# A change to a kernel

A Trainium2 kernel in raw Bass for eight cores. Each change is traced through the code before it is run; then its result is given, and at the end why.

## The reference

~~~python
import math
import jax, jax.numpy as jnp
from jax import lax
import numpy as np
D_MODEL = 1024
BATCH = 4
SEQ = 4096
DEPTH = 1
MLA_HEADS = 8
MLA_Q_RANK = 256
MLA_KV_RANK = 128
MLA_NOPE = 64
MLA_ROPE = 32
MLA_V = 64
SWA_Q_HEADS = 16
SWA_KV_HEADS = 2
SWA_HEAD = 64
WINDOW = 128
BLOCK = 128
REL_BUCKETS = 32
REL_MAX_DIST = 128
D_FF = 4 * D_MODEL
ROPE_THETA = 10000.0
EPS = 1e-6
IN_SIZES = (MLA_Q_RANK, MLA_KV_RANK, MLA_ROPE,
            SWA_Q_HEADS * SWA_HEAD, SWA_KV_HEADS * SWA_HEAD, SWA_KV_HEADS * SWA_HEAD,
            D_MODEL, D_MODEL)
D_IN = sum(IN_SIZES)
kernel_name = "hybrid_mla_swa_gated_adaln_block"
def rmsnorm(x, g):
    xf = x.astype(jnp.float32)
    y = xf * lax.rsqrt(jnp.mean(xf * xf, axis=-1, keepdims=True) + EPS)
    return (y * g.astype(jnp.float32)).astype(x.dtype)
def modulate(h, shift, scale):
    return h * (1 + scale[:, None, :]) + shift[:, None, :]
def apply_rope(t, pos):
    half = t.shape[-1] // 2
    inv = ROPE_THETA ** (-jnp.arange(half, dtype=jnp.float32) / half)
    ang = pos.astype(jnp.float32)[..., None] * inv
    cos = jnp.cos(ang)[:, :, None, :]
    sin = jnp.sin(ang)[:, :, None, :]
    t1 = t[..., :half].astype(jnp.float32)
    t2 = t[..., half:].astype(jnp.float32)
    return jnp.concatenate([t1 * cos - t2 * sin, t1 * sin + t2 * cos], axis=-1).astype(t.dtype)
def rel_bucket(rel):
    n = jnp.maximum(rel, 0)
    max_exact = REL_BUCKETS // 2
    nf = jnp.maximum(n, 1).astype(jnp.float32)
    large = max_exact + (jnp.log(nf / max_exact) / math.log(REL_MAX_DIST / max_exact)
                         * (REL_BUCKETS - max_exact)).astype(jnp.int32)
    large = jnp.minimum(large, REL_BUCKETS - 1)
    return jnp.where(n < max_exact, n, large)
def mla_attention(q_lat, kv_lat, k_rope_raw, pos, g_q, g_kv, w_uq, w_ukv):
    B, S, _ = q_lat.shape
    q = jnp.einsum('bsr,rhd->bshd', rmsnorm(q_lat, g_q), w_uq)
    q_nope = q[..., :MLA_NOPE]
    q_pe = apply_rope(q[..., MLA_NOPE:], pos)
    kv = jnp.einsum('bsr,rhd->bshd', rmsnorm(kv_lat, g_kv), w_ukv)
    k_nope = kv[..., :MLA_NOPE]
    v = kv[..., MLA_NOPE:]
    k_pe = apply_rope(k_rope_raw[:, :, None, :], pos)[:, :, 0, :]
    scale = (MLA_NOPE + MLA_ROPE) ** -0.5
    nblk = S // BLOCK
    qn = q_nope.reshape(B, nblk, BLOCK, MLA_HEADS, MLA_NOPE).transpose(1, 0, 2, 3, 4)
    qp = q_pe.reshape(B, nblk, BLOCK, MLA_HEADS, MLA_ROPE).transpose(1, 0, 2, 3, 4)
    k_idx = jnp.arange(S)
    def one_block(args):
        i, qn_i, qp_i = args
        s = (jnp.einsum('bqhd,bkhd->bhqk', qn_i, k_nope)
             + jnp.einsum('bqhd,bkd->bhqk', qp_i, k_pe)).astype(jnp.float32) * scale
        q_idx = i * BLOCK + jnp.arange(BLOCK)
        mask = k_idx[None, :] <= q_idx[:, None]
        s = jnp.where(mask[None, None], s, -jnp.inf)
        p = jax.nn.softmax(s, axis=-1).astype(v.dtype)
        return jnp.einsum('bhqk,bkhd->bqhd', p, v)
    out = lax.map(one_block, (jnp.arange(nblk), qn, qp))
    return out.transpose(1, 0, 2, 3, 4).reshape(B, S, MLA_HEADS * MLA_V)
def swa_attention(q, k, v, pos, sinks, rel_bias):
    B, S = q.shape[0], q.shape[1]
    nblk = S // BLOCK
    G = SWA_Q_HEADS // SWA_KV_HEADS
    qb = q.reshape(B, nblk, BLOCK, SWA_KV_HEADS, G, SWA_HEAD)
    def band(t):
        tb = t.reshape((B, nblk, BLOCK) + t.shape[2:])
        pad = [(0, 0), (1, 0)] + [(0, 0)] * (tb.ndim - 2)
        prev = jnp.pad(tb, pad)[:, :-1]
        return jnp.concatenate([prev, tb], axis=2)
    kb, vb = band(k), band(v)
    s = jnp.einsum('bnqhgd,bnkhd->bnhgqk', qb, kb).astype(jnp.float32) * (SWA_HEAD ** -0.5)
    pq = pos.reshape(B, nblk, BLOCK)
    pk = band(pos)
    bucket = rel_bucket(pq[..., :, None] - pk[..., None, :])
    bias = rel_bias[:, bucket]
    bias = bias.reshape((SWA_KV_HEADS, G) + bias.shape[1:]).transpose(2, 3, 0, 1, 4, 5)
    s = s + bias.astype(jnp.float32)
    a = jnp.arange(BLOCK)[:, None]
    b = jnp.arange(2 * BLOCK)[None, :]
    dist = BLOCK + a - b
    band_ok = (dist >= 0) & (dist < WINDOW)
    blk = jnp.arange(nblk)[:, None, None]
    k_ok = (blk * BLOCK - BLOCK + b[None]) >= 0
    mask = band_ok[None] & k_ok
    s = jnp.where(mask[None, :, None, None], s, -jnp.inf)
    sink = jnp.broadcast_to(
        sinks.reshape(SWA_KV_HEADS, G)[None, None, :, :, None, None].astype(jnp.float32),
        s.shape[:-1] + (1,))
    p = jax.nn.softmax(jnp.concatenate([s, sink], axis=-1), axis=-1)[..., :-1]
    out = jnp.einsum('bnhgqk,bnkhd->bnqhgd', p.astype(vb.dtype), vb)
    return out.reshape(B, S, SWA_Q_HEADS * SWA_HEAD)
def setup_inputs(seed: int = 0) -> dict:
    key = jax.random.key(seed)
    ks = jax.random.split(key, 24)
    f32 = jnp.float32
    nrm = lambda k, shape, s: jax.random.normal(k, shape, f32) * s
    x = jax.random.normal(ks[0], (BATCH, SEQ, D_MODEL), f32)
    c = jax.random.normal(ks[1], (BATCH, D_MODEL), f32)
    start = jax.random.randint(ks[2], (BATCH, 1), 0, 1024, dtype=jnp.int32)
    positions = start + jnp.arange(SEQ, dtype=jnp.int32)[None, :]
    return {
        "x": x,
        "c": c,
        "positions": positions,
        "rel_bias": nrm(ks[3], (SWA_Q_HEADS, REL_BUCKETS), 0.5),
        "ada_w": nrm(ks[4], (DEPTH, D_MODEL, 6 * D_MODEL), 0.5 * D_MODEL ** -0.5),
        "ada_b": nrm(ks[5], (DEPTH, 6 * D_MODEL), 0.02),
        "ln_mix_g": 1.0 + nrm(ks[6], (DEPTH, D_MODEL), 0.01),
        "w_in": nrm(ks[7], (DEPTH, D_MODEL, D_IN), D_MODEL ** -0.5),
        "b_gate": nrm(ks[8], (DEPTH, 2 * D_MODEL), 0.02),
        "mla_q_norm_g": 1.0 + nrm(ks[9], (DEPTH, MLA_Q_RANK), 0.01),
        "mla_kv_norm_g": 1.0 + nrm(ks[10], (DEPTH, MLA_KV_RANK), 0.01),
        "w_uq": nrm(ks[11], (DEPTH, MLA_Q_RANK, MLA_HEADS, MLA_NOPE + MLA_ROPE), MLA_Q_RANK ** -0.5),
        "w_ukv": nrm(ks[12], (DEPTH, MLA_KV_RANK, MLA_HEADS, MLA_NOPE + MLA_V), MLA_KV_RANK ** -0.5),
        "swa_sinks": nrm(ks[13], (DEPTH, SWA_Q_HEADS), 0.5),
        "w_o_mla": nrm(ks[14], (DEPTH, MLA_HEADS * MLA_V, D_MODEL), (MLA_HEADS * MLA_V) ** -0.5),
        "w_o_swa": nrm(ks[15], (DEPTH, SWA_Q_HEADS * SWA_HEAD, D_MODEL), (SWA_Q_HEADS * SWA_HEAD) ** -0.5),
        "w_o": nrm(ks[16], (DEPTH, D_MODEL, D_MODEL), D_MODEL ** -0.5),
        "ln_mlp_g": 1.0 + nrm(ks[17], (DEPTH, D_MODEL), 0.01),
        "w_ff1": nrm(ks[18], (DEPTH, D_MODEL, D_FF), D_MODEL ** -0.5),
        "w_ff2": nrm(ks[19], (DEPTH, D_FF, D_MODEL), D_FF ** -0.5),
        "ln_final_g": 1.0 + nrm(ks[20], (D_MODEL,), 0.01),
    }
def reference(x, c, positions, rel_bias, ada_w, ada_b, ln_mix_g, w_in, b_gate,
              mla_q_norm_g, mla_kv_norm_g, w_uq, w_ukv, swa_sinks, w_o_mla, w_o_swa, w_o,
              ln_mlp_g, w_ff1, w_ff2, ln_final_g):
    B, S, D = x.shape
    HQ, HKV = SWA_Q_HEADS, SWA_KV_HEADS
    bounds = []
    acc = 0
    for sz in IN_SIZES[:-1]:
        acc += sz
        bounds.append(acc)
    for l in range(DEPTH):
        mod = jax.nn.silu(c) @ ada_w[l] + ada_b[l]
        sh1, sc1, ga1, sh2, sc2, ga2 = jnp.split(mod, 6, axis=-1)
        h = modulate(rmsnorm(x, ln_mix_g[l]), sh1, sc1)
        proj = h @ w_in[l]
        q_lat, kv_lat, k_rope, q_s, k_s, v_s, gl_a, gl_b = jnp.split(proj, bounds, axis=-1)
        y_mla = mla_attention(q_lat, kv_lat, k_rope, positions,
                              mla_q_norm_g[l], mla_kv_norm_g[l], w_uq[l], w_ukv[l])
        y_swa = swa_attention(q_s.reshape(B, S, HQ, SWA_HEAD),
                              k_s.reshape(B, S, HKV, SWA_HEAD),
                              v_s.reshape(B, S, HKV, SWA_HEAD),
                              positions, swa_sinks[l], rel_bias)
        g_a = jax.nn.sigmoid(gl_a + b_gate[l, :D])
        g_b = jax.nn.sigmoid(gl_b + b_gate[l, D:])
        merged = g_a * (y_mla @ w_o_mla[l]) + g_b * (y_swa @ w_o_swa[l])
        x = x + ga1[:, None, :] * (merged @ w_o[l])
        h = modulate(rmsnorm(x, ln_mlp_g[l]), sh2, sc2)
        u = jnp.square(jax.nn.relu(h @ w_ff1[l]))
        x = x + ga2[:, None, :] * (u @ w_ff2[l])
    return rmsnorm(x, ln_final_g)
~~~

## The kernel

This version passes the check below. Parts that the changes do not touch are left out, as marked.

~~~python
import math
from contextlib import ExitStack
import numpy as np
import concourse.bass as bass
import concourse.mybir as mybir
from concourse.bass_utils import run_bass_kernel_spmd
F32 = mybir.dt.float32
BF16 = mybir.dt.bfloat16
I32 = mybir.dt.int32
AF = mybir.ActivationFunctionType
ALU = mybir.AluOpType
D = 1024
S_LEN = 4096
T = 2048
# ... lines 15 to 24 left out
class Sched:
# ... lines 26 to 197 left out
    def _filter(self, e, evs):
        best = {}
        for (key, val) in evs:
            if key[0] == "eng":
                src = key[1]
# ... lines 203 to 219 left out
    def op(self, e, fn, reads=(), writes=(), sig=True, cost=0.5):
        if self.cap is not None:
            self.cap.append((self.op, (e, fn), {"reads": reads, "writes": writes, "sig": sig}, e, tuple(reads),
                             tuple(writes), sig, cost, 0))
            return
        waits = self._deps(e, reads, writes)
        if not sig:
            self.pending[e][0].extend(reads)
            self.pending[e][1].extend(writes)
            self.prog[e].append((waits, fn, None))
            return
        if self.cnt[e] >= EPOCH:
            self.epoch[e] += 1
            self.cnt[e] = 0
        self.cnt[e] += 1
        key = ("eng", e, self.epoch[e])
        ev = (key, self.cnt[e])
        pr, pw = self.pending[e]
        self._commit(ev, list(reads) + pr, list(writes) + pw)
        self.pending[e] = ([], [])
        self.prog[e].append((waits, fn, (key, 1)))
    def dma(self, e, out, in_, semkey, reads=(), writes=(), group=False, **kw):
        if self.cap is not None:
            nb = out.size() * (2 if out.dtype == BF16 else 4)
            self.cap.append((self.dma, (e, out, in_, semkey), dict(kw, reads=reads, writes=writes, group=group), e,
                             tuple(reads), tuple(writes), True, 0.9 if e == "pool" else 0.05, nb))
            return
        key = ("dma", semkey)
        if group:
            waits = [w for w in self._deps(e, reads, writes) if w[0] != key]
        else:
            waits = self._deps(e, reads, writes)
            prev = self.dma_cnt.get(key, 0)
            if prev > 0 and self.seen[e].get(key, -1) < prev and all(w[0] != key for w in waits):
                waits.append((key, prev))
                self.seen[e][key] = prev
        self.dma_cnt[key] = self.dma_cnt.get(key, 0) + 16
        ev = (key, self.dma_cnt[key])
        if group:
            self.seen[e].pop(key, None)
        self._commit(ev, reads, writes)
        def fn(eng, out=out, in_=in_, kw=kw):
            return eng.dma_start(out=out, in_=in_, **kw)
        self.prog[e].append((waits, fn, (key, 16)))
# ... lines 264 to 309 left out
class Arena:
    def __init__(self, base, limit, plan=None):
        self.base = base
# ... lines 313 to 315 left out
    def alloc(self, nbytes, p0, p1, names=""):
        nbytes = (nbytes + 63) // 64 * 64
        i = len(self.reqs)
        self.reqs.append((nbytes, p0, p1))
        if self.plan is None:
            return self.base
        assert self.plan["reqs"][i] == (nbytes, p0, p1), "allocation sequence changed between passes"
        off = self.plan["offs"][i]
        if names:
            self.sched.region(off, nbytes, names.split())
        return off
# ... lines 327 to 345 left out
    def solve(self):
        idx = range(len(self.reqs))
        R = self.reqs
# ... lines 349 to 360 left out
def build_program(plan=None):
    nc = bass.Bass("TRN2", target_bir_lowering=False)
    def din(name, shape, dt=F32):
        return nc.dram_tensor(name, list(shape), dt, kind="ExternalInput").ap()
    xo_d = din("xo", [D, T])
    xs_d = din("xs", [D, T])
# ... lines 367 to 388 left out
    scr_d = nc.dram_tensor("scr", [16, 384], F32).ap()
    with ExitStack() as st:
        S = Sched(nc, st)
        ARENA_BYTES = 207 * 1024
        arena = st.enter_context(nc.sbuf_tensor("arena", [128, ARENA_BYTES // 2], BF16))
        psum_all = st.enter_context(nc.psum_tensor("psb", [128, 4096], F32))
        A = Arena(0, ARENA_BYTES, plan)
        A.sched = S
        S.live = plan is not None
        def V(off, dt, nelem, shape=None, parts=(0, 128)):
            esz = 2 if dt == BF16 else 4
            v = arena[parts[0]:parts[1], off // 2:(off + nelem * esz) // 2]
            if dt != BF16:
                v = v.bitcast(dt)
            if shape is not None:
                names = " ".join("d%d" % i for i in range(len(shape)))
                kw = {"d%d" % i: shape[i] for i in range(len(shape))}
                v = v.rearrange("p (%s) -> p %s" % (names, names), **kw)
            return v
        def PS(i):
            return psum_all[:, 512 * i:512 * i + 512]
# ... lines 410 to 420 left out
        def mm(out, lhsT, rhs, start, stop, R, Wr, sig=None):
            if sig is None:
                sig = stop
            S.op("pe", lambda e: e.matmul(out, lhsT=lhsT, rhs=rhs, start=start, stop=stop),
                 reads=R, writes=Wr, sig=sig,
                 cost=cost_of("pe", out, lhsT))
        def act(out, in_, func, R, Wr, **kw):
            S.op("act", lambda e: e.activation(out=out, in_=in_, func=func, **kw), reads=R, writes=Wr,
                 cost=cost_of("act", out))
        def tt(eng, out, in0, in1, op, R, Wr):
            S.op(eng, lambda e: e.tensor_tensor(out=out, in0=in0, in1=in1, op=op), reads=R, writes=Wr,
                 cost=cost_of(eng, out, in0, in1))
        def ts(eng, out, in0, s1, s2, op0, op1, R, Wr):
            if s2 is None:
                S.op(eng, lambda e: e.tensor_scalar(out=out, in0=in0, scalar1=s1, scalar2=None, op0=op0),
                     reads=R, writes=Wr, cost=cost_of(eng, out, in0))
            else:
                S.op(eng, lambda e: e.tensor_scalar(out=out, in0=in0, scalar1=s1, scalar2=s2, op0=op0, op1=op1),
                     reads=R, writes=Wr, cost=cost_of(eng, out, in0))
        def stt(out, in0, scalar, in1, op0, op1, R, Wr):
            S.op("dve", lambda e: e.scalar_tensor_tensor(out=out, in0=in0, scalar=scalar, in1=in1, op0=op0, op1=op1),
                 reads=R, writes=Wr, cost=cost_of("dve", out, in0, in1))
        def cp(eng, out, in_, R, Wr):
            S.op(eng, lambda e: e.tensor_copy(out=out, in_=in_), reads=R, writes=Wr, cost=cost_of(eng, out, in_))
# ... lines 445 to 465 left out
        gm1 = cons(F32, 8)
# ... lines 467 to 481 left out
        sh1 = modT[:, 0:8]
# ... lines 483 to 486 left out
        S.dma("sp", cT, ct_d, "c0", writes=["cT"])
        S.dma("sp", small, small_d, "c3", writes=["small"])
# ... lines 489 to 491 left out
        for tg in range(4):
            S.dma("sp", posi[32 * tg:32 * tg + 32, :],
                  pos_d[:, RW * tg:RW * tg + RW].partition_broadcast(32), "c10", writes=["posi"], group=True)
        S.dma("sp", adab, adab_d, "c1", writes=["adab"])
        S.dma("sp", gains, gains_d, "c2", writes=["gains"])
# ... lines 497 to 502 left out
        S.dma("sp", wkvxf, kc_src(win_d, 0, QC + KVC), "wkvx", writes=["wkvxf"])
        S.dma("sp", hv, hv_d, "c4", writes=["hv"])
        S.dma("sp", relT[0:32, :], relT_d, "c5", writes=["relT"])
        S.dma("sp", eoh[0:32, :], eoh_d, "c6", writes=["eoh"])
        for gg in range(2):
            S.dma("sp", esink[64 * gg:64 * gg + 64, :], sinks_d[:, 8 * gg:8 * gg + 8].partition_broadcast(64), "c8",
                  writes=["esink"], group=True)
        o_ada0 = A.alloc(4 * 8192, 0, 0, "ada0")
        ada0 = [V(o_ada0 + i * 8192, BF16, 8 * 512, [8, 512]) for i in range(4)]
        for i in range(4):
            S.dma("pool", ada0[i], kc_src(adaw_d, 512 * i, 512 * i + 512), ("ada0", i), writes=[("ada0", i)])
# ... lines 514 to 516 left out
        NXB = 4
        o_xst = A.alloc(NXB * 8 * 512 * 2, 0, 1, "xst")
        xbs = [V(o_xst + i * 8 * 512 * 2, BF16, 8 * 512, [8, 512]) for i in range(NXB)]
        seq = [(own, g) for g in range(4) for own in (True, False)]
        def x_load(i):
            own, g = seq[i]
            src = xo_d if own else xs_d
            S.dma("pool", xbs[i % NXB], src.rearrange("(kc p) n -> p kc n", p=128)[:, :, 512 * g:512 * g + 512],
                  ("xst", i % NXB), writes=[("xst", i % NXB)])
# ... lines 526 to 532 stand in the diff
        act(scT, cT, AF.Silu, ["cT"], ["scT"])
        def ada_mm(i, w, wkey):
            for jj in range(4):
                j = 4 * i + jj
                for kc in range(8):
                    mm(PS(7)[:, j:j + 1], w[:, kc, 128 * jj:128 * jj + 128], scT[:, kc:kc + 1], kc == 0, kc == 7,
                       [wkey, "scT"], [("ps", 7)])
            tt("dve", modT[:, 4 * i:4 * i + 4], PS(7)[:, 4 * i:4 * i + 4], adab[:, 4 * i:4 * i + 4], ALU.add,
               [("ps", 7), "adab"], [("mod", i) if i < 4 else "mod2"])
        o_tabO = A.alloc(T * 4, 0, 3, "tabO")
        o_tabX = A.alloc(T * 4, 0, 1, "tabX")
        tabO = V(o_tabO, F32, T)
        tabX = V(o_tabX, F32, T)
# ... lines 546 to 549 left out
        cp("dve", posf, posi, ["posi"], ["posf"])
        for col in range(2):
            ts("dve", angt, posf, ropec[:, 0:1], ropec[:, 1 + col:2 + col], ALU.mult, ALU.add,
               ["posf", "small"], ["angt"])
            ts("dve", kf, angt, 1.0 / TWO_PI, None, ALU.mult, None, ["angt"], ["kf"])
            cp("dve", posi, kf, ["kf"], ["kint", "posi"])
            cp("dve", kf, posi, ["kint"], ["kf"])
            stt(angt, kf, -CW1, angt, ALU.mult, ALU.add, ["kf", "angt"], ["angt"])
            stt(angt, kf, -CW2, angt, ALU.mult, ALU.add, ["kf", "angt"], ["angt"])
            ts("dve", kf, angt, math.pi, -TWO_PI, ALU.is_gt, ALU.mult, ["angt"], ["kf"])
            tt("dve", angt, angt, kf, ALU.add, ["angt", "kf"], ["angt"])
            ts("dve", kf, angt, -math.pi, TWO_PI, ALU.is_lt, ALU.mult, ["angt"], ["kf"])
            tt("dve", angt, angt, kf, ALU.add, ["angt", "kf"], ["angt"])
            ts("dve", angt, angt, math.pi, -math.pi, ALU.min, ALU.max, ["angt"], ["angt"])
            act(rtab[col], angt, AF.Sin, ["angt"], [("rtab", col)])
            p0 = 64 * col
            for tg in range(4):
                src = rtab[col][32 * tg:32 * tg + 32, :]
                cs = slice(RW * (tg % 2), RW * (tg % 2) + RW)
                if tg < 2:
                    for rep in range(2):
                        S.dma("sp", tabO[p0 + 32 * rep:p0 + 32 * rep + 32, cs], src, ("tabO", col),
                              reads=[("rtab", col)], writes=[("tabO", col)], group=True)
                else:
                    S.dma("sp", tabX[p0:p0 + 32, cs], src, ("tabX", col), reads=[("rtab", col)],
                          writes=[("tabX", col)], group=True)
# ... lines 576 to 578 left out
        S.dma("sp", wukvf, wukv_d, "wukv", reads=[("xst", 0)], writes=["wukvf"])
        S.dma("sp", wuqf, wuq_d.rearrange("(kc p) n -> p kc n", p=128), "wuq", writes=["wuqf"])
# ... lines 581 to 585 left out
        mm(PS(6)[0:16, 0:128], relT[0:32, :], eoh[0:32, :], True, True, ["relT", "eoh"], [("ps", 6)])
        for i in range(4):
            ada_mm(i, ada0[i], ("ada0", i))
        MODS = [("mod", i) for i in range(4)]
        memset("pool", wtab[0:16, :], NEG * 8.0, ["wtab"])
        act(wtab[0:16, 127:255], PS(6)[0:16, 0:128], AF.Copy, [("ps", 6)], ["wtab"], scale=8.0)
        S.dma("sp", scr_d, wtab[0:16, :], "c11", reads=["wtab"], writes=["scr"])
        act(esink, esink, AF.Exp, ["esink"], ["esink"])
        stt(gm1, modT[:, 8:16], 1.0, g1T, ALU.add, ALU.mult, [("mod", 2), ("mod", 3), "gains"], ["gm1"])
        bvk = cons(F32, 4)
        blk_of = ((0, 0, 128), (1, 128, 128), (2, 256, 128), (3, 384, 96))
        for (col, c0, M) in blk_of:
            for kc in range(8):
                mm(PS(6)[0:M, col:col + 1], wkvxf[:, kc, c0:c0 + M], sh1[:, kc:kc + 1], kc == 0, kc == 7,
                   ["wkvxf", ("mod", 0), ("mod", 1)], [("ps", 6)])
            cp("dve", bvk[0:M, col:col + 1], PS(6)[0:M, col:col + 1], [("ps", 6)], ["bvk"])
        o_wx = A.alloc(8 * (KVC + QC) * 2, 0, 1, "wx")
        wx = V(o_wx, BF16, 8 * (KVC + QC), [8, KVC + QC])
        for kc in range(8):
            ts("dve", wx[:, kc, :], wkvxf[:, kc, :], gm1[:, kc:kc + 1], None, ALU.mult, None,
               ["wkvxf", "gm1"], [("wx", kc)])
        ts("dve", wukv, wukvf, gkvT[:, 0:1], None, ALU.mult, None, ["wukvf", "small"], ["wukv"])
# ... lines 608 to 614 stand in the diff
        o_rs1 = A.alloc(512 * 4, 0, 1, "rstd1")
        sq1 = [V(o_sq1 + i * 8192, BF16, 8 * 512, [8, 512]) for i in range(2)]
        rstd1 = V(o_rs1, F32, 512)
        o_rown = A.alloc(T * 4, 0, 3, "rown")
        rown = V(o_rown, F32, T)
# ... lines 620 to 622 left out
            o_ = o_kt + i * (1024 + 3 * 2048)
            kts[i]["sqk"] = V(o_, BF16, 512)
            for q_, nm in enumerate(("rk", "tkv", "t12")):
                kts[i][nm] = V(o_ + 1024 + 2048 * q_, F32, 512)
        o_qt = A.alloc(2 * 512 * 2 + 3 * 2048, 1, 1, "sqq rq tq")
# ... lines 628 to 634 stand in the diff
        rt2 = V(o_rr2 + 2048, F32, 512)
# ... lines 636 to 642 stand in the diff
        R2 = slice(64, 96)
        HA = slice(0, 64)
        HB = slice(64, 128)
# ... lines 646 to 652 stand in the diff
            b = j % 2
            for q in range(4):
                blk = 4 * G + q
                mm(PS(pb)[:, 128 * q:128 * q + 128], kvn[:, 128 * blk:128 * blk + 128],
                   wukv[:, 512 + 128 * j:640 + 128 * j], True, True, ["wukv", ("kvn", G)], [("ps", pb)], sig=(q == 3))
            dst = Vb[b][:, 4 * G:4 * G + 4, :].rearrange("p a (s c) -> p a s c", c=64)[:, :, 0:3:2, :]
            src = PS(pb)[:, :].rearrange("p (a s c) -> p a s c", a=4, s=2)
            if eng == "act":
                act(dst, src, AF.Copy, [("ps", pb)], [("V%d" % b, G)])
            else:
                cp("dve", dst, src, [("ps", pb)], [("V%d" % b, G)])
        def k_build(j, G, pb, engs=("dve", "dve")):
            b = j % 2
            cs = slice(512 * G, 512 * G + 512)
            mm(PS(pb)[:, :], wukv[:, 128 * j:128 * j + 128], kvn[:, cs], True, True, ["wukv", ("kvn", G)], [("ps", pb)])
            for e, hs in ((0, HA), (1, HB)):
                if engs[e] == "act":
                    act(Kb[b][e][HA, cs], PS(pb)[hs, :], AF.Copy, [("ps", pb)], [("K%d" % b, e, G)])
                else:
                    cp("dve", Kb[b][e][HA, cs], PS(pb)[hs, :], [("ps", pb)], [("K%d" % b, e, G)])
        def q_tile(j, e):
            return (Qe[j], ("Qe", j)) if e == 0 else (Qo[j % 2], ("Qo", j % 2))
        def qn_build(j, g, pb, engs=("dve", "dve")):
            cs = slice(512 * g, 512 * g + 512)
            for kc in range(2):
                mm(PS(pb)[:, :], wuq[:, kc, 256 * j:256 * j + 128], qn[:, kc, cs], kc == 0, kc == 1,
                   ["wuq", ("qn", g)], [("ps", pb)])
            for e, hs in ((0, HA), (1, HB)):
                qt, qk = q_tile(j, e)
                if engs[e] == "act":
                    act(qt[HA, cs], PS(pb)[hs, :], AF.Copy, [("ps", pb)], [qk + (g, 0)])
                else:
                    cp("dve", qt[HA, cs], PS(pb)[hs, :], [("ps", pb)], [qk + (g, 0)])
        def qr_build(j, g, pb):
            cs = slice(512 * g, 512 * g + 512)
            for kc in range(2):
                mm(PS(pb)[:, :], wuq[:, kc, 256 * j + 128:256 * j + 256], qn[:, kc, cs], kc == 0, kc == 1,
                   ["wuq", ("qn", g)], [("ps", pb)])
            tt("dve", rt1[HA, :], PS(pb)[HA, :], tabO[HA, cs], ALU.mult, [("ps", pb), ("tabO", 0)], ["rt1"])
            tt("dve", rt2[HA, :], PS(pb)[HB, :], tabO[HB, cs], ALU.mult, [("ps", pb), ("tabO", 1)], ["rt2"])
            for e in range(2):
                qt, qk = q_tile(j, e)
                rs_ = slice(32 * e, 32 * e + 32)
                tt("dve", qt[R2, cs], rt1[rs_, :], rt2[rs_, :], ALU.add, ["rt1", "rt2"], [qk + (g, 1)])
        def x_group(i):
            own, g = seq[i]
            xb = xbs[i % NXB]
            xk = ("xst", i % NXB)
            sq = sq1[i % 2]
            G = g if own else 4 + g
            cs = slice(512 * g, 512 * g + 512)
            ks = slice(512 * G, 512 * G + 512)
            act(sq[:, 0:4, :], xb[:, 0:4, :], AF.Square, [xk], [("sq1", i % 2, 0)])
            if own:
                act(sq[:, 4:8, :], xb[:, 4:8, :], AF.Square, [xk], [("sq1", i % 2, 1)])
            else:
                tt("dve", sq[:, 4:8, :], xb[:, 4:8, :], xb[:, 4:8, :], ALU.mult, [xk], [("sq1", i % 2, 1)])
            for kc in range(8):
                mm(PS(0)[:, :], ones_bf, sq[:, kc, :], kc == 0, kc == 7, [("sq1", i % 2, kc // 4), "ones_bf"], [("ps", 0)])
# ... lines 712 to 716 left out
            if not own:
                cp("dve", rh[:, 2 * g:2 * g + 2, :], rstd1.rearrange("p (q a b) -> p q a b", a=2, b=128)[:, :, 0, :],
                   [rkey], [("rh", g)])
# ... lines 720 to 766 left out
        def ho_step(n):
            kc, hc = n // 2, n % 2
            cs = slice(1024 * hc, 1024 * hc + 1024)
            xb = xf[n % 2]
            xk = ("xf", n % 2)
            tt("pool", xb, xb, rown[:, cs], ALU.mult, [xk, ("rown", 2 * hc), ("rown", 2 * hc + 1)], [xk])
            ts("pool", ho[:, kc, cs], xb, gm1[:, kc:kc + 1], sh1[:, kc:kc + 1], ALU.mult, ALU.add,
               [xk, "gm1", ("mod", 0), ("mod", 1)], [("ho", 2 * hc, kc), ("ho", 2 * hc + 1, kc)])
            if n + 2 < 16:
                ho_load(n + 2)
# ... lines 777 to 791 left out
        def slot_key(s):
            return ("ring", s) if s < NSLOT else "ring%d" % s
        class Ring:
# ... lines 795 to 812 left out
            def pump(self):
                while self.next_load < len(pieces):
# ... lines 815 to 820 left out
                    for (shape, parts, col0, src) in pieces[i]:
                        S.dma("pool", slot_view(s, shape, parts, col0), src, ("ring", s), writes=[slot_key(s)],
                              group=(len(pieces[i]) > 1))
# ... lines 824 to 862 left out
        for (b, e) in ((0, 1), (1, 0), (1, 1)):
            S.dma("sp", Kb[b][e][R2, :], Kb[0][0][R2, :], ("kpe", b, e), reads=[("Kpe0", 0, G) for G in range(8)],
                  writes=[("Kpe%d" % b, e, G) for G in range(8)] if (b, e) != (0, 0) else [])
        def ada_piece(i):
            s = RING.slot(PI_ADA[i])
            ada_mm(i, slot_view(s, [8, 512]), slot_key(s))
            RING.release(PI_ADA[i])
# ... lines 870 to 884 stand in the diff
                for i in range(2):
                    w = 512 - 128 * i
                    us.append([(4 * c + i, 0, w, 128 * i, 0), (16 + 4 * c + i, 512, w, 128 * i, 1 + i % 2)])
                us.append([(4 * c + 2, 0, 256, 256, 0), (16 + 4 * c + 2, 256, 256, 256, 1),
                           (4 * c + 3, 512, 128, 384, 0), (16 + 4 * c + 3, 640, 128, 384, 2)])
# ... lines 890 to 892 left out
        u_acc = {}
        actr = [0]
        def mla_front(k):
            h, c, first, last, u = units[k]
            j, e, b = h // 2, h % 2, (h // 2) % 2
            if first:
                u_acc[(h, c)] = ACC[actr[0] % 3]
# ... lines 900 to 902 left out
            for (t, off, w, qo, mk) in u:
                out = PS(sb + off // 512)[:, off % 512:off % 512 + w]
                mm(out, Kb[b][e][0:96, 128 * t:128 * t + 128], qt[0:96, 512 * c + qo:512 * c + 512], True, mk is None,
                   [("K%d" % b, e, t // 4), ("Kpe%d" % b, e, t // 4), qk + (c, 0), qk + (c, 1)],
                   [("ps", sb + off // 512)])
                if mk is not None:
                    mm(PS(sb + off // 512)[:, off % 512:off % 512 + 128], ident_bf, masks[:, mk, :], False, True,
                       ["ident", "masks"], [("ps", sb + off // 512)])
            pi = k % NP
            src = psum_all[:, 512 * sb:512 * sb + 1024]
            dst = Pt[pi]
            if u[0][2] == 384:
                src = src.rearrange("p (a b) -> p a b", a=2)[:, :, 0:384]
                dst = dst.rearrange("p (a b) -> p a b", a=2)[:, :, 0:384]
            elif len(u) == 4:
                src = src[:, 0:768]
                dst = dst[:, 0:768]
            act(dst, src, AF.Exp, [("ps", sb), ("ps", sb + 1)], [("P", pi)], scale=SC_MLA)
        def mla_back(k):
            h, c, first, last, u = units[k]
            j, e = h // 2, h % 2
            ab = u_acc[(h, c)]
            pi = k % NP
            for n_, (t, off, w, qo, mk) in enumerate(u):
                mm(PS(ab)[:, qo:512], v_lhs(t, h), Pt[pi][:, off:off + w], first and n_ == 0, last and n_ == len(u) - 1,
# ... lines 928 to 943 stand in the diff
                steps.append(("K", j, 0.22, 1.2, lambda j=j, G=G: k_build(j, G, 7)))
                steps.append(("K", j, 0.4, 0.7, lambda j=j, G=G: v_build(j, G, 7)))
            for g in range(4):
                steps.append(("Q", j, 0.44, 1.2, lambda j=j, g=g: qn_build(j, g, 7)))
                steps.append(("Q", j, 0.44, 2.6, lambda j=j, g=g: qr_build(j, g, 7)))
        pe_t = [0.0]
        dve_t = [0.0]
        def do_step():
            kind, ix, pc, dc, fn = steps.pop(0)
# ... lines 953 to 969 stand in the diff
                h, c, first, last, u = units[k - 2]
# ... lines 971 to 1017 stand in the diff
        o_yswa = A.alloc(8 * T * 2, 4, 5, "yswa")
        o_rs = A.alloc(4 * 512 * 4, 4, 4, "rs")
        o_Ps = A.alloc(4 * 512 * 2, 4, 4, "Ps")
        Ps = [V(o_Ps + i * 1024, BF16, 512) for i in range(4)]
        pctr = [0]
        qsT = V(o_qs, BF16, 4 * T, [4, T])
        ksT = V(o_ks, BF16, T)
        kprev = V(o_ks + T * 2, BF16, T)
        vs = V(o_vs, BF16, 16 * 128, [16, 128])
        vprev = V(o_vs + 16 * 128 * 2, BF16, 16 * 128, [16, 128])
        yswa = V(o_yswa, BF16, 8 * T, [8, T])
        def qs_project(i2):
            s = RING.slot(PI_QS[i2])
            w = slot_view(s, [8, 512])
            for mcl in range(4):
                for g in range(4):
                    pb = (mcl * 4 + g) % 4
                    for kc in range(8):
                        mm(PS(pb)[:, :], w[:, kc, 128 * mcl:128 * mcl + 128], ho[:, kc, 512 * g:512 * g + 512],
                           kc == 0, kc == 7, [slot_key(s), ("ho", g, kc)], [("ps", pb)])
                    if g % 2 == 0:
                        act(qsT[:, mcl, 512 * g:512 * g + 512], PS(pb)[:, :], AF.Copy, [("ps", pb)], ["qsT"])
# ... lines 1040 to 1049 stand in the diff
            cs = slice(512 * g, 512 * g + 512)
            pb = 4 + g % 2
            for kc in range(8):
                mm(PS(pb)[:, :], wkv2[:, kc, 0:128], ho[:, kc, cs], kc == 0, kc == 7,
                   [slot_key(s), ("ho", g, kc)], [("ps", pb)])
            cp("dve", ksT[:, cs], PS(pb)[:, :], [("ps", pb)], ["ksT"])
            pb = 6 + g % 2
            for j in range(4):
                for kc in range(8):
# ... lines 1059 to 1067 stand in the diff
            if nm == "k":
                P4 = prev.rearrange("p (q a b) -> p q a b", a=2, b=128)
                O4 = own.rearrange("p (q a b) -> p q a b", a=2, b=128)
                H4 = halo.rearrange("p (q b) -> p q b", b=128)
                hk, ok_, pk = "khalo", "ksT", "kprev"
            else:
                P4 = prev.rearrange("p (q a) b -> p q a b", a=2)
                O4 = own.rearrange("p (q a) b -> p q a b", a=2)
                H4 = halo
                hk, ok_, pk = "vhalo", "vs", "vprev"
            ts("dve", P4[:, :, 0, :], H4, s0, None, ALU.mult, None, [hk, "hv"], [pk])
            ts("dve", P4[:, :, 1, :], H4, s1, None, ALU.mult, None, [hk, "hv"], [pk])
            stt(P4[:, 1:8, 0, :], O4[:, 0:7, 1, :], s1, P4[:, 1:8, 0, :], ALU.mult, ALU.add, [ok_, "hv", pk], [pk])
            stt(P4[:, :, 1, :], O4[:, :, 0, :], s0, P4[:, :, 1, :], ALU.mult, ALU.add, [ok_, "hv", pk], [pk])
# ... lines 1082 to 1087 stand in the diff
        sitems = [(n, half, sel) for half in range(2) for n in range(16) for sel in range(2)]
        s_pi = {}
        sdef = []
        def swa_front(i):
            n, half, sel = sitems[i]
            qcols = slice(128 * n, 128 * n + 128)
            kt, kk = ((kprev, "kprev"), (ksT, "ksT"))[sel]
            if n == 0 and sel == 0 and half == 1:
                qs_project(1)
                RING.release(PI_QS[1])
            sb = [2 * (i % 2) + gg for gg in range(2)]
            for gg in range(2):
                rp = slice(64 * gg, 64 * gg + 64)
                mm(PS(sb[gg])[:, :], kt[rp, qcols], qsT[rp, 0:4, qcols], True, False, [kk, "qsT"],
                   [("ps", sb[gg])])
            s_pi[i] = []
            for gg in range(2):
                h0 = 8 * gg + 4 * half
                mm(PS(sb[gg])[:, :], antiI, bias8[:, sel, h0:h0 + 4, :], False, True, ["antiI", "bias8"],
# ... lines 1107 to 1110 left out
                act(Ps[pi], PS(sb[gg])[:, :], AF.Exp, [("ps", sb[gg])], [("Ps", pi)], scale=0.125)
        def swa_back(i, now):
            n, half, sel = sitems[i]
            qcols = slice(128 * n, 128 * n + 128)
            ab = 4 + n % 2
            sumb = 6 + n % 2
            vt, vk = ((vprev, "vprev"), (vs, "vs"))[sel]
            for gg in range(2):
                pi = s_pi[i][gg]
                rp = slice(64 * gg, 64 * gg + 64)
                mm(PS(ab)[rp, :], vt[:, n, rp], Ps[pi], sel == 0, sel == 1, [vk, ("Ps", pi)], [("ps", ab)])
            for gg in range(2):
                pi = s_pi[i][gg]
                rp = slice(64 * gg, 64 * gg + 64)
                lhs1 = hones if (n == 0 and sel == 0) else ones_bf[:, 0:64]
                mm(PS(sumb)[rp, :], lhs1, Ps[pi], sel == 0, sel == 1, ["hones", "ones_bf", ("Ps", pi)],
                   [("ps", sumb)])
            if sel == 1:
                ri = n % 4
                rs = V(o_rs + ri * 2048, F32, 512)
                def stage_n(ri=ri, rs=rs, sumb=sumb, half=half):
                    tt("dve", rs.rearrange("p (a b) -> p a b", a=4), PS(sumb)[:, :].rearrange("p (a b) -> p a b", a=4),
                       esink[:, 4 * half:4 * half + 4].unsqueeze(2).broadcast_to([128, 4, 128]), ALU.add,
                       [("ps", sumb), "esink"], [("rs", ri)])
                    act(rs, rs, AF.Ln, [("rs", ri)], [("rs", ri)])
                    act(rs, rs, AF.Exp, [("rs", ri)], [("rs", ri)], scale=-1.0)
                sdef.append((now + 1, stage_n))
                def stage_y(ab=ab, half=half, qcols=qcols, ri=ri, rs=rs):
                    tt("dve", yswa[:, 4 * half:4 * half + 4, qcols],
                       PS(ab)[:, :].rearrange("p (a b) -> p a b", a=4),
                       rs.rearrange("p (a b) -> p a b", a=4), ALU.mult,
                       [("ps", ab), ("rs", ri)], ["yswa"])
# ... lines 1143 to 1165 left out
        for m in range(8):
# ... lines 1167 to 1171 left out
            for g in range(4):
# ... lines 1173 to 1193 left out
                act(gB, PS(pbase + 1)[:, :], AF.Sigmoid, [("ps", pbase + 1), "small"], [("gB", tb)],
                    bias=bgT[:, 8 + m:9 + m])
# ... lines 1196 to 1209 left out
        def tail_ones(g, pb):
# ... lines 1211 to 1213 left out
            act(rst[g % 2], PS(pb)[:, :], AF.Ln, [("ps", pb), "epst"], [("rst", g % 2)],
                scale=1.0 / D, bias=epst[:, 0:1])
# ... lines 1216 to 1266 left out
        def ff1_tile(w, s, fg0, fc, fl, g):
# ... lines 1268 to 1276 left out
            act(rl, PS(pb)[:, :], AF.Relu, [("ps", pb), ("b1T", fg0)], [("rl", rb)],
                bias=b1T[:, fg0 + fl:fg0 + fl + 1])
# ... lines 1279 to 1327 left out
        S.final_wait("sp", [("out", g, q) for g in range(4) for q in range(4)])
# ... lines 1329 to 1433 left out
        m["masks"] = _mask_tiles(half)
# ... lines 1435 to 1446 left out
~~~

## The check

Each version is built for the chip and then run in the instruction-level simulator with its race detector on. The run must end, and the outputs must be finite and agree with the reference within bounds. A version can fail by a data race, a semaphore race, a deadlock, NaN or inf, wrong values, a read of memory that it has not written, or a refusal by the build. The simulator fills memory that was never written with NaN and refuses most reads of bytes that still belong to an earlier tile. The race detector takes semaphore waits and drains, with what follows from them, as order. Queue order serves between TensorE's matmuls and transposes, except in the row-tile case below; on another engine it does not order a compute instruction's write after an earlier compute instruction's read, whatever the distance. It also counts as data races, when nothing orders them, two engines on one PSUM bank and 32-partition quadrant, reads included; two matmuls from different row tiles of one tiling mode into one bank and quadrant; and two Pool instructions in which different Q7 cores both read or both write the same 16 partitions, the cores being counted from each operand's start partition. A wait on an engine's compute instruction covers its earlier compute instructions. Most reads of SBUF or PSUM bytes last written under another tensor's name are refused, padding included.

## Change 1, to the kernel above

~~~diff
--- before.py
+++ after.py
@@ -526,7 +526,7 @@
         for i in range(NXB):
             x_load(i)
         S.dma("pool", ident_bf, ident_d, "c9", writes=["ident"])
-        o_mask = A.alloc(3 * 128 * 2, 0, 3, "masks")
+        o_mask = A.alloc(3 * 128 * 2, 0, 3.5, "masks")
         masks = V(o_mask, BF16, 3 * 128, [3, 128])
         S.dma("pool", masks, masks_d.rearrange("m p n -> p m n"), "c13", writes=["masks"])
         S.dma("pool", antiI, antiI_d, "c7", writes=["antiI"])
@@ -608,7 +608,7 @@
         for kc in range(2):
             ts("dve", wuq[:, kc, :], wuqf[:, kc, :], gqT[:, kc:kc + 1], None, ALU.mult, None, ["wuqf", "small"], ["wuq"])
         o_kvn = A.alloc(S_LEN * 2, 1, 3, "kvn")
-        o_K = [A.alloc(2 * S_LEN * 2, 1 + 2 * b, 3, "K%d Kpe%d" % (b, b)) for b in range(2)]
+        o_K = [A.alloc(2 * S_LEN * 2, 1 + 2 * b, 3 + 0.5 * b, "K%d Kpe%d" % (b, b)) for b in range(2)]
         kvn = V(o_kvn, BF16, S_LEN)
         Kb = [[V(o_K[b] + e * S_LEN * 2, BF16, S_LEN) for e in range(2)] for b in range(2)]
         o_sq1 = A.alloc(2 * 8 * 512 * 2, 0, 1, "sq1")
@@ -628,7 +628,7 @@
         sqq = V(o_qt, BF16, 2 * 512, [2, 512])
         rq = V(o_qt + 2048, F32, 512)
         tq = [V(o_qt + 4096 + 2048 * i, F32, 512) for i in range(2)]
-        o_rh = A.alloc(8 * 128 * 4, 1, 4, "rh")
+        o_rh = A.alloc(8 * 128 * 4, 1, 3.5, "rh")
         rh = V(o_rh, F32, 8 * 128, [8, 128])
         o_rr2 = A.alloc(2 * 2048, 1, 3, "rt1 rt2")
         rt1 = V(o_rr2, F32, 512)
@@ -636,7 +636,7 @@
         o_qn = A.alloc(2 * T * 2, 1, 3, "qn")
         qn = V(o_qn, BF16, 2 * T, [2, T])
         o_Qe = A.alloc(4 * T * 2, 1, 5, "Qe")
-        o_Qo = A.alloc(2 * T * 2, 1, 3, "Qo")
+        o_Qo = A.alloc(2 * T * 2, 1, 3.5, "Qo")
         Qe = [V(o_Qe + i * T * 2, BF16, T) for i in range(4)]
         Qo = [V(o_Qo + i * T * 2, BF16, T) for i in range(2)]
         R0 = slice(0, 32)
@@ -646,7 +646,7 @@
         def rstd_of(dst, key, pb, n):
             act(dst, PS(pb)[:, :], AF.Ln, [("ps", pb), "epst"], [key], scale=1.0 / n, bias=epst[:, 0:1])
             act(dst, dst, AF.Exp, [key], [key], scale=-0.5)
-        o_V = [A.alloc(32 * 192 * 2, 1 + 2 * b, 3, "V%d" % b) for b in range(2)]
+        o_V = [A.alloc(32 * 192 * 2, 1 + 2 * b, 3 + 0.5 * b, "V%d" % b) for b in range(2)]
         Vb = [V(o_V[b], BF16, 32 * 192, [32, 192]) for b in range(2)]
         memset("pool", Vb[0][:, :, 64:128], 1.0, [("V0", "one")])
         def v_build(j, G, pb, eng="dve"):
@@ -870,15 +870,15 @@
         SC_MLA = 96.0 ** -0.5
         memset("pool", Vb[1][:, :, 64:128], 1.0, [("V1", "one")])
         NP = 3
-        o_P = A.alloc(NP * 1024 * 2, 3, 3, "P")
-        o_rr = A.alloc(512 * 4, 3, 3, "rr")
+        o_P = A.alloc(NP * 1024 * 2, 3, 3.5, "P")
+        o_rr = A.alloc(512 * 4, 3, 3.5, "rr")
         Pt = [V(o_P + i * 2048, BF16, 1024) for i in range(NP)]
         rr = [V(o_rr, F32, 512)]
         def v_lhs(t, h):
             return Vb[(h // 2) % 2][:, t, 64 * (h % 2):64 * (h % 2) + 128]
         units = []
-        for h in range(8):
-            for c in range(4):
+        for j in range(4):
+            for h, c in [(2 * j + e, c) for c in range(4) for e in range(2)]:
                 us = []
                 for t in range(4 * c):
                     us.append([(t, 0, 512, 0, None), (16 + t, 512, 512, 0, None)])
@@ -928,16 +928,22 @@
                    [("V%d" % (j % 2), t // 4), ("V%d" % (j % 2), "one"), ("P", pi)], [("ps", ab)], sig=(n_ == len(u) - 1))
             if last:
                 cs = slice(512 * c, 512 * c + 512)
-                ri = 0
                 hy, hs = ((HA, HB), (HB, HA))[e]
-                if h == 0:
-                    act(rr[ri][hy, :], PS(ab)[hs, :], AF.Ln, [("ps", ab)], [("rr", ri)])
-                    act(rr[ri][hy, :], rr[ri][hy, :], AF.Exp, [("rr", ri)], [("rr", ri)], scale=-1.0)
+                R = rr[0]
+                def scale_y(e_, ab_):
+                    hy_ = (HA, HB)[e_]
+                    tt("dve", Qe[j][hy_, cs], PS(ab_)[hy_, :], R[hy_, :], ALU.mult,
+                       [("ps", ab_), ("rr", e_)], [("Qe", j, c, 0), ("Qe", j, c, 1)])
+                if c % 2 == 1:
+                    act(R[hy, :], PS(ab)[hs, :], AF.Ln, [("ps", ab)], [("rr", e)])
+                    if e == 1:
+                        act(R, R, AF.Exp, [("rr", 0), ("rr", 1)], [("rr", 0), ("rr", 1)], scale=-1.0)
+                        scale_y(0, u_acc[(h - 1, c)])
+                        scale_y(1, ab)
                 else:
-                    S.op("dve", lambda e_, ri=ri, ab=ab, hy=hy, hs=hs: e_.reciprocal(out=rr[ri][hy, :], in_=PS(ab)[hs, :]),
-                         reads=[("ps", ab)], writes=[("rr", ri)])
-                tt("dve", Qe[j][hy, cs], PS(ab)[hy, :], rr[ri][hy, :], ALU.mult,
-                   [("ps", ab), ("rr", ri)], [("Qe", j, c, 0), ("Qe", j, c, 1)])
+                    S.op("dve", lambda e_, ab=ab, hy=hy, hs=hs: e_.reciprocal(out=R[hy, :], in_=PS(ab)[hs, :]),
+                         reads=[("ps", ab)], writes=[("rr", e)])
+                    scale_y(e, ab)
         steps = []
         for j in range(1, 4):
             for G in range(8):
@@ -953,17 +959,49 @@
             pe_t[0] += pc
             dve_t[0] = max(dve_t[0], pe_t[0]) + dc
             fn()
+        o_bias = A.alloc(2 * 16 * 128 * 2, 3.5, 4, "bias8")
+        bias8 = V(o_bias, BF16, 2 * 16 * 128, [2, 16, 128])
+        o_xh = A.alloc(2 * 1024 * 4, 3.5, 3.5, "xh")
+        xh = [V(o_xh + i * 4096, F32, 1024) for i in range(2)]
+        o_hx = A.alloc(8 * 1024 * 2, 3.5, 4, "hx")
+        hx = V(o_hx, BF16, 8 * 1024, [8, 1024])
+        o_halo = A.alloc(2 * 8 * 128 * 2, 4, 4, "khalo vhalo")
+        khalo = V(o_halo, BF16, 8 * 128)
+        vhalo = V(o_halo + 8 * 128 * 2, BF16, 8 * 128, [8, 128])
+        def late_loads():
+            halo_load(0)
+            halo_load(1)
+            for sel, base in ((0, 255), (1, 127)):
+                for hq in range(4):
+                    src = bass.AP(scr_d.tensor, base - 127 + 4 * hq * 384, [[1, 128], [384, 4], [1, 128]])
+                    S.dma("pool", bias8[:, sel, 4 * hq:4 * hq + 4, :], src, "c12", reads=["scr"], writes=["bias8"],
+                          group=True)
+        def halo_load(kc):
+            S.dma("sp", xh[kc % 2].rearrange("p (q b) -> p q b", b=128), xs_d[128 * kc:128 * kc + 128, :].rearrange(
+                "p (q a b) -> p q a b", a=2, b=128)[:, :, 0, :], ("xh", kc % 2), writes=[("xh", kc % 2)])
+        def halo_step(kc):
+            xb = xh[kc % 2]
+            xk = ("xh", kc % 2)
+            tt("pool", xb, xb, rh.rearrange("p q b -> p (q b)"), ALU.mult, [xk] + [("rh", G) for G in range(4)], [xk])
+            ts("pool", hx[:, kc, :], xb, gm1[:, kc:kc + 1], sh1[:, kc:kc + 1], ALU.mult, ALU.add,
+               [xk, "gm1", ("mod", 0), ("mod", 1)], [("hx", kc)])
+            if kc + 2 < 8:
+                halo_load(kc + 2)
         for k in range(len(units) + 2):
             if k < len(units):
                 h, c, first, last, u = units[k]
                 if first and c == 0 and h % 2 == 0 and h > 0:
                     while steps and steps[0][1] <= h // 2:
                         do_step()
-                if first and c == 2:
+                if first and c == 0 and h == 6:
+                    late_loads()
+                if first and c == 3:
                     ada_piece(4 + h)
                     pe_t[0] += 0.8
-                if first and c in (1, 3):
-                    ho_step(2 * h + c // 2)
+                if first and h < 4:
+                    ho_step(2 * c + h % 2 + 8 * (h // 2))
+                if first and h >= 6:
+                    halo_step(2 * c + h % 2)
                 mla_front(k)
                 pe_t[0] += 0.00042 * sum(x[2] for x in u)
             if k >= 2:
@@ -971,47 +1009,25 @@
                 mla_back(k - 2)
                 pe_t[0] += 0.00042 * sum(x[2] for x in u)
                 if last:
-                    dve_t[0] = max(dve_t[0], pe_t[0]) + (0.8 if h == 0 else 4.1)
+                    dve_t[0] = max(dve_t[0], pe_t[0]) + (4.1 if c % 2 == 0 else 1.5 * (h % 2))
                 if steps and dve_t[0] <= pe_t[0] and h // 2 + 1 >= steps[0][1]:
                     do_step()
         assert not steps
         stt(gm2, modT[:, 32:40], 1.0, g2T, ALU.add, ALU.mult, ["mod2", "gains"], ["mod2"])
         cp("dve", sh2b, modT[:, 24:32], ["mod2"], ["sh2b"])
-        o_bias = A.alloc(2 * 16 * 128 * 2, 4, 4, "bias8")
-        bias8 = V(o_bias, BF16, 2 * 16 * 128, [2, 16, 128])
-        for sel, base in ((0, 255), (1, 127)):
-            for hq in range(4):
-                src = bass.AP(scr_d.tensor, base - 127 + 4 * hq * 384, [[1, 128], [384, 4], [1, 128]])
-                S.dma("pool", bias8[:, sel, 4 * hq:4 * hq + 4, :], src, "c12", reads=["scr"], writes=["bias8"], group=True)
-        o_xh = A.alloc(8 * 1024 * 2, 4, 4, "xh")
-        xh = V(o_xh, BF16, 8 * 1024, [8, 8, 128])
-        o_hx = A.alloc(8 * 256 * 4 + 2 * 8 * 256 * 2, 4, 4, "htmp hx")
-        htmp = V(o_hx, F32, 8 * 256, [8, 2, 128])
-        hx = [V(o_hx + 8 * 256 * 4 + i * 4096, BF16, 8 * 256, [8, 256]) for i in range(2)]
-        o_halo = A.alloc(2 * 8 * 128 * 2, 4, 4, "khalo vhalo")
-        khalo = V(o_halo, BF16, 8 * 128)
-        vhalo = V(o_halo + 8 * 128 * 2, BF16, 8 * 128, [8, 128])
-        def halo_h(G):
-            for q in range(2):
-                tt("dve", htmp[:, :, q, :], xh[:, :, 2 * G + q, :],
-                   rh[:, 2 * G + q, :].unsqueeze(1).broadcast_to([128, 8, 128]), ALU.mult,
-                   ["xh", ("rh", G)], [("htmp", q)])
+        def halo_mm(P):
+            pb = 4 + P % 2
             for kc in range(8):
-                act(hx[G % 2][:, kc, :], htmp[:, kc, :, :].rearrange("p a b -> p (a b)"), AF.Identity,
-                    [("htmp", 0), ("htmp", 1), "gm1", ("mod", 0), ("mod", 1)], [("hx", G % 2)], scale=gm1[:, kc:kc + 1], bias=sh1[:, kc:kc + 1])
-        def halo_mm(G):
-            h_ = hx[G % 2]
-            hk_ = ("hx", G % 2)
-            pb = 4 + G % 2
-            for kc in range(8):
-                mm(PS(pb)[:, 0:256], wkv2[:, kc, 0:128], h_[:, kc, :], kc == 0, kc == 7, [slot_key(s), hk_], [("ps", pb)])
-            for q in range(2):
+                mm(PS(pb)[:, :], wkv2[:, kc, 0:128], hx[:, kc, 512 * P:512 * P + 512], kc == 0, kc == 7,
+                   [slot_key(s), ("hx", kc)], [("ps", pb)])
+            cp("dve", khalo[:, 512 * P:512 * P + 512], PS(pb)[:, :], [("ps", pb)], ["khalo"])
+            pb = 6 + P % 2
+            for q in range(4):
                 for kc in range(8):
-                    mm(PS(pb)[:, 256 + 128 * q:384 + 128 * q], h_[:, kc, 128 * q:128 * q + 128], wkv2[:, kc, 128:256],
-                       kc == 0, kc == 7, [slot_key(s), hk_], [("ps", pb)])
-            cp("dve", khalo[:, 256 * G:256 * G + 256], PS(pb)[:, 0:256], [("ps", pb)], ["khalo"])
-            cp("dve", vhalo[:, 2 * G:2 * G + 2, :], PS(pb)[:, 256:512].rearrange("p (a b) -> p a b", a=2),
-               [("ps", pb)], ["vhalo"])
+                    mm(PS(pb)[:, 128 * q:128 * q + 128], hx[:, kc, 512 * P + 128 * q:512 * P + 128 * q + 128],
+                       wkv2[:, kc, 128:256], kc == 0, kc == 7, [slot_key(s), ("hx", kc)], [("ps", pb)])
+            act(vhalo[:, 4 * P:4 * P + 4, :], PS(pb)[:, :].rearrange("p (a b) -> p a b", a=4), AF.Copy,
+                [("ps", pb)], ["vhalo"])
         o_qs = A.alloc(4 * T * 2, 4, 4, "qsT")
         o_ks = A.alloc(2 * T * 2, 4, 4, "ksT kprev")
         o_vs = A.alloc(2 * 16 * 128 * 2, 4, 4, "vs vprev")
@@ -1040,10 +1056,6 @@
                     else:
                         cp("dve", qsT[:, mcl, 512 * g:512 * g + 512], PS(pb)[:, :], [("ps", pb)], ["qsT"])
         S.capture()
-        for kc in range(8):
-            S.dma("pool", xh[:, kc, :, :], xs_d[128 * kc:128 * kc + 128, :].rearrange(
-                "p (q a b) -> p q a b", a=2, b=128)[:, :, 0, :], "xh", writes=["xh"], group=True)
-        qs_project(0)
         s = RING.slot(PI_KSVS)
         wkv2 = slot_view(s, [8, 256])
         for g in range(4):
@@ -1059,9 +1071,8 @@
                     mm(PS(pb)[:, 128 * j:128 * j + 128], ho[:, kc, 512 * g + 128 * j:512 * g + 128 * j + 128],
                        wkv2[:, kc, 128:256], kc == 0, kc == 7, [slot_key(s), ("ho", g, kc)], [("ps", pb)])
             act(vs[:, 4 * g:4 * g + 4, :], PS(pb)[:, :].rearrange("p (a b) -> p a b", a=4), AF.Copy, [("ps", pb)], ["vs"])
-        for G in range(4):
-            halo_h(G)
-            halo_mm(G)
+        for P in range(2):
+            halo_mm(P)
         s0 = hv[:, 0:1]
         s1 = hv[:, 1:2]
         for (prev, own, halo, nm) in ((kprev, ksT, khalo, "k"), (vprev, vs, vhalo, "v")):
@@ -1082,6 +1093,7 @@
         o_hones = A.alloc(64 * 2, 4, 4, "hones")
         hones = V(o_hones, BF16, 64)
         ts("dve", hones, ones_bf[:, 0:64], s0, None, ALU.mult, None, ["ones_bf", "hv"], ["hones"])
+        qs_project(0)
         S.arrange()
         RING.release(PI_QS[0])
         RING.release(PI_KSVS)
~~~

### Trace

1. Hunks in order.
- `masks` ends at 3.5.
- `K1`/`V1` live 3 to 3.5; `K0`/`V0` still end at 3.
- `rh` ends at 3.5 (was 4); `Qo` ends at 3.5.
- `P` and `rr` live 3 to 3.5. Units run pair by pair, chunk by chunk, head e=0 then e=1.
- `mla_back`: odd chunks use Ln/Exp on ACT for both heads together; even chunks use a DVE reciprocal per head; `("rr", e)` keys.
- New `bias8` (3.5–4, 8192 B), `xh` (3.5, 8192 B), `hx` (3.5–4, 16384 B) and `late_loads`, `halo_load`, `halo_step`. Ho, ada and halo steps are placed anew.
- Old halo code is removed; `halo_mm(P)` uses whole banks 4/5 and 6/7.
- `qs_project(0)` moves after `hones`.

2. Unit order. For j=0 it is (h0,c0), (h1,c0), (h0,c1), ... (h1,c3). Chunk c has 4c+3 units: 3, 7, 11, 15. `first and c == 0 and h % 2 == 0 and h > 0` still hits h=2,4,6, each the start of a pair, and drains the steps for j=h//2. K, V and Qo of pair j are therefore built before its first front.

3. Does building for pair j+1 overwrite buffers that pair j-1 still needs? The step condition takes h from unit k-2, so a V build for j+1 is popped only once backs of pair j run. The K readers of pair j-1 are already emitted. The two-slot `Vb`, `Kb` and `Qo` hold.

4. Accumulators. `ACC[actr[0] % 3]`: for (h0,c1), (h1,c1), (h0,c2), (h1,c2), the banks are A, B, C, A after relabelling. On odd c, A is held until the last back of (h1,c1), where `scale_y(0, u_acc[(h - 1, c)])` reads it. The next write to A is in the back of (h1,c2), emitted after the whole (h0,c2) chain in C. The `("ps", ab)` keys carry that order.

5. `rr`. On odd c, e=0: hy=HA, hs=HB, and Ln writes R[0:64] under `("rr",0)`. For e=1, Ln writes R[64:128]; then Exp over all 128 rows lists both keys, and both halves are written by then. Even chunks write and consume each half separately. A later overwrite waits for the reading multiply through the same key. Both multiply inputs start in the same quadrant. ACT reads one half of the bank and DVE the other half, after Exp, so no bank×quadrant pair collides.

6. Does the output overwrite live queries? Outputs go to `Qe[j][HA, cs]` and `Qe[j][HB, cs]`; the latter covers rope rows 64–95 of the even head. Every front of (h0,c) is emitted before the last back of either head, and the writes name both `("Qe", j, c, 0)` and `(…, 1)`. Other chunks are different columns. Odd-head queries sit in `Qo`. No live query is lost.

7. Helper indices. `ho_step(2 * c + h % 2 + 8 * (h // 2))` gives 0,1,…,7 for h=0,1 and 8,…,15 for h=2,3: each once, in order, as the two-buffer prefetch needs. `ada_piece(4 + h)` at c=3 gives 4,…,11 in order. `halo_step(2 * c + h % 2)` gives 0,…,7.

8. Halo data. `halo_load(0)` and `(1)` precede `halo_step(0)`; step kc then loads kc+2 into the slot it has finished, ordered by `("xh", kc % 2)`. Source and view are both [128,8,128] F32, so the sp DMA casts nothing. The pool multiply sees [128,1024] on both inputs and all four `("rh", G)` keys, all in SBUF. `hx` is BF16, written under `("hx", kc)` with `gm1` and `sh1`. `rh` is last read at kc=7, within 3.5. The bias load casts F32 to BF16 and is on pool (SWDGE), which permits it.

9. Do the new buffers overwrite a phase-3 buffer still in use? At the first unit k of h=6, `late_loads()` and `halo_step(0)` come before `mla_front(k)`. `kvn`, `qn`, `rt1`, `rt2` and `wuq` have no reader left, since the while loop popped the last steps; K0's fronts are all emitted. `rown` and the `ho_step` buffers finished in pair 1. But `mla_back(k - 2)` at k and k+1 belongs to (h5,c3), and `v_lhs(t, 5)` is `Vb[0]`. `V0` ends at 3 and the new buffers start at 3.5, so the allocator may give them V0's bytes.

10. Extent of that gap. The late units are t=13,29 and t=14,30,15,31. A block is 192·2=384 B, so V0 bytes 4992–6143 and 11136–12287 are still needed: 2304 of 12288. What is emitted ahead of both backs is `xh`, `bias8` and `hx[:,0,:]` (2 KiB); `halo_step(1)` comes at k+3, afterwards. An overlap would take bytes that are still to be read for y of head 5 in chunk 3. Waits from regions could not restore the data. `solve` is left out, so the offsets, and whether this happens, are not visible.

11. Is an allocation made before the loop a problem for region tracking? `K1`, starting at 3, is allocated before the phase-1 `sq1` in passing code, so allocation order need not be lifetime order.

12. Space. At 3.5 the newcomers are 8192+8192+16384=32768 B, while kvn 8192, K0 16384, V0 12288, qn 8192 and rown 8192 have gone, 53248 B. Phase 4 loses the old 16384 B `xh` and the 4096 B `rh`. The totals shrink; only fragmentation is unseen.

13. `halo_mm(P)`: P=0 covers columns 0–511 and P=1 512–1023, one bank each. V groups close one 128-column group before the next starts, so clearing the bits does no harm to finished data. `s` and `wkv2` are set before the call; `qs_project` has its own local `s`. `khalo` and `vhalo` are fully written before the mixing operations.

14. Moving `qs_project(0)`. It writes banks 0–3 and `qsT`, read first by `swa_front`. Both ring pieces were held together before, and are released in the same order after `arrange`. `hones` does not read `qsT`.

15. Weighing. Arithmetic, accumulator rotation, keys and shapes close. The riskiest new access is the `late_loads` write against the two pending backs that read `V0`; no printed line closes it, and the data at stake are 2304 particular bytes. Many other freed bytes (K0, kvn, qn, rown) are candidates. The forecast leans to a pass, with wrong values as the main alternative.

Verdict before the run: it passes the check (chance of passing: 64 in 100).

### Result

The version passed the check. It also gave the right result on a Trainium2 chip.

## Why change 1 passed

A near version gave wrong values:

~~~text
output 0 (4, 4096, 1024): relative error 5.753e-02 (under 2e-2 is asked for); farthest at (0, 5, 262): -0.6129669547080994 for 0.43405523896217346
~~~

From that version to this one:

~~~diff
--- before.py
+++ after.py
@@ -1000,7 +1000,7 @@
                     pe_t[0] += 0.8
                 if first and h < 4:
-                    ho_step(4 * h + c)
+                    ho_step(2 * c + h % 2 + 8 * (h // 2))
                 if first and h >= 6:
-                    halo_step(4 * (h - 6) + c)
+                    halo_step(2 * c + h % 2)
                 mla_front(k)
                 pe_t[0] += 0.00042 * sum(x[2] for x in u)
~~~

The easiest place to break was the pairing of each helper index with the staging buffer it reads. `ho_step(n)` multiplies whatever `xf[n % 2]` holds, writes `ho[:, n // 2, …]`, then calls `ho_load(n + 2)`. `halo_step(kc)` does the same with `xh[kc % 2]` and `halo_load(kc + 2)`. Both are right only if the even indices come in rising order with none skipped, and the odd ones likewise, as 0, 1, 2, … does; that rule comes from the code.

The new unit order alternates heads inside a chunk, so `2 * c + h % 2 + 8 * (h // 2)` gives 0 to 15 and `2 * c + h % 2` gives 0 to 7.

The near version had `4 * h + c` and `4 * (h - 6) + c`, which under the same order both start 0, 4, 1, 5, 2, 6, 3, 7. `halo_step(4)` then finds slice 2 in `xh[0]` and writes it as `hx[:, 4, :]`; only slices 0 and 1 come out right. `ho_step` fails alike (the body of `ho_load` is left out). Every buffer is written and the tracked keys still order the accesses, so nothing races: finite data lands under the wrong slice. That fits relative error 5.753e-02. The message names no buffer, but those two calls are the only lines that differ.

The trace in hindsight. Step 7 decided it: both index formulas run in order, "as the two-buffer prefetch needs", which is exactly what the near version breaks. Step 10 has a false count: "2304 of 12288". `v_lhs(t, 5)` takes columns 64 to 191, 256 of the 384 bytes in each block, so the six blocks need 1536 bytes; step 15 repeats it as "2304 particular bytes". The doubt of steps 9, 10 and 15, buffers of phase 3.5 over `V0` ahead of two pending backs, rested on the left-out `solve`. The result shows that it did no harm with this plan; the offsets remain unseen. Step 12 left fragmentation open, and the build settles that.

To carry over. When a change reorders the loop that calls a helper with a prefetch distance of two and a buffer chosen by index parity, list the indices in the new call order and check that they still rise by one.
